# A change to a kernel

A Trainium2 kernel in Tile. Each change is traced through the code before it is run; then its result is given, and at the end why.

## The inputs

From the reference program:

~~~python
D_MODEL = 2048
BATCH = 1
SEQ = 1024
DEPTH = 1
PLE_DIM = 256
D_MIX = D_MODEL
D_GLA = D_MIX // 2
D_SB = D_MIX - D_GLA
GLA_HEADS = 4
GLA_DK = (D_GLA // 2) // GLA_HEADS
GLA_DV = D_GLA // GLA_HEADS
GLA_GATE_RANK = 16
GLA_TAU = 16.0
GLA_CHUNK = 64
SB_HEADS = 8
SB_DH = D_SB // SB_HEADS
SB_BLOCK = 128
EPS = 1e-6
GLA_QK = GLA_HEADS * GLA_DK
SPLITS = [GLA_QK, GLA_QK, D_GLA, D_GLA, GLA_GATE_RANK, D_SB, D_SB, D_SB, D_SB]
D_IN = sum(SPLITS)
kernel_name = "hybrid_gla_stickbreaking_parallel_heads"
_drawn_inputs = setup_inputs
def setup_inputs(seed: int = 0) -> dict:
    key = jax.random.key(seed)
    ks = jax.random.split(key, 12)
    f32 = jnp.float32
    x = jax.random.normal(ks[0], (BATCH, SEQ, D_MODEL), f32)
    p = jax.random.normal(ks[1], (DEPTH, BATCH, SEQ, PLE_DIM), f32)
    g_pre = 1.0 + 0.02 * jax.random.normal(ks[2], (DEPTH, D_MODEL), f32)
    w_in = jax.random.normal(ks[3], (DEPTH, D_MODEL, D_IN), f32) * D_MODEL ** -0.5
    w_a2 = jax.random.normal(ks[4], (DEPTH, GLA_GATE_RANK, GLA_QK), f32) * GLA_GATE_RANK ** -0.5
    b_a = 0.1 * jax.random.normal(ks[5], (DEPTH, GLA_QK), f32)
    g_gla_head = 1.0 + 0.02 * jax.random.normal(ks[6], (DEPTH, GLA_DV), f32)
    w_out = jax.random.normal(ks[7], (DEPTH, D_MIX, D_MODEL), f32) * D_MIX ** -0.5
    g_post = 1.0 + 0.02 * jax.random.normal(ks[8], (DEPTH, D_MODEL), f32)
    w_ple_gate = jax.random.normal(ks[9], (DEPTH, D_MODEL, D_MODEL), f32) * D_MODEL ** -0.5
    b_ple_gate = 0.02 * jax.random.normal(ks[10], (DEPTH, D_MODEL), f32)
    w_ple_proj = jax.random.normal(ks[11], (DEPTH, PLE_DIM, D_MODEL), f32) * PLE_DIM ** -0.5
    return {"x": x, "p": p, "g_pre": g_pre, "w_in": w_in, "w_a2": w_a2, "b_a": b_a,
            "g_gla_head": g_gla_head, "w_out": w_out, "g_post": g_post,
            "w_ple_gate": w_ple_gate, "b_ple_gate": b_ple_gate, "w_ple_proj": w_ple_proj}
def setup_inputs(seed=0):
    import zlib
    import numpy as np
    out = dict(_drawn_inputs(seed))
    spreads = {}
    factors = {}
    for name, (base, spread) in spreads.items():
        noise = np.random.default_rng([zlib.crc32(name.encode()), seed]).standard_normal(out[name].shape)
        drawn = base * np.exp(spread * noise) if base else spread * noise
        out[name] = __import__('jax').numpy.asarray(drawn.astype(out[name].dtype))
    for name, factor in factors.items():
        out[name] = (out[name] * factor).astype(out[name].dtype)
    return out
~~~

## The kernel

This version passes the check below.

~~~python
from collections import deque
import functools
import heapq
import itertools
import numpy as np
import concourse.bass as bass
from concourse import mybir
from concourse._compat import with_exitstack
F32 = mybir.dt.float32
F32R = mybir.dt.float32r
U8 = mybir.dt.uint8
U16 = mybir.dt.uint16
AF = mybir.ActivationFunctionType
ALU = mybir.AluOpType
P = 128
D = 2048
T = 1024
HT = 512
KT = D // P
HALVES = (0, 1)
GLA_HEADS = 4
SB_HEADS = 8
DK = 128
TAU = 16.0
EPS = 1e-6
PLE = 256
LEVELS = (64, 32, 16, 8, 4, 2, 1)
OFF_GQ, OFF_GK, OFF_GV, OFF_GG, OFF_LR = 0, 512, 1024, 2048, 3072
OFF_SQ, OFF_SK, OFF_SV, OFF_SG = 3088, 4112, 5136, 6160
def unit_offsets():
    offs = []
    for h in range(GLA_HEADS):
        offs += [OFF_GK + P * h, OFF_GQ + P * h, OFF_GV + 2 * P * h, OFF_GV + 2 * P * h + P]
    for h in range(SB_HEADS):
        offs += [OFF_SK + P * h, OFF_SQ + P * h, OFF_SV + P * h]
    offs += [OFF_GG + P * n for n in range(8)]
    offs += [OFF_SG + P * n for n in range(8)]
    return offs
N_UNITS = len(unit_offsets())
GATE0 = 40
EARLY_GATES = 4
LATE_SOLO = 2
SOLO = 3
RATE_GLA = 1.0
W0, W1, W2 = 3, 6, 1
RATE_SB = 0.9
W3 = 10
V_MID, V_END, VW = ("X", "X"), ("E", "E"), 3
L1, L2, PERIOD = 8, 8, 5
D0, D1, D2 = 42, 10, 5
@with_exitstack
def layer(ctx, tc, xT, w_in, w_lr, w_a2, b_a, g_pre, g_head, w_out, g_post,
          w_g, b_g, w_p, pT, ident, masks, sel_in, out):
    nc = tc.nc
    V, A, G, PE = nc.vector, nc.scalar, nc.gpsimd, nc.tensor
    dma = nc.sync.dma_start
    dma2 = nc.sync.dma_start
    const = ctx.enter_context(tc.tile_pool(name="const", bufs=1))
    act = ctx.enter_context(tc.tile_pool(name="act", bufs=1))
    wpool = ctx.enter_context(tc.tile_pool(name="w", bufs=4))
    dram = ctx.enter_context(tc.tile_pool(name="dram", bufs=1, space=bass.MemoryType.DRAM))
    psum = ctx.enter_context(tc.tile_pool(name="psum", bufs=1, space=bass.MemoryType.PSUM))
    serial = [0]
    def nm(base):
        serial[0] += 1
        return f"{base}_{serial[0]}"
    def ps(tag):
        bufs = {"dn": 4, "z": 2, "t": 1, "o": 1}[tag]
        return psum.tile([P, HT], F32, tag=tag, name=nm(tag), bufs=bufs)
    def load_const(ap, dt=F32):
        t = const.tile(list(ap.shape), dt, name=nm("c"))
        dma(t, ap)
        return t
    def mm(o, lhsT, rhs, start, stop):
        PE.matmul(o, lhsT, rhs, start=start, stop=stop)
    def f(t):
        return t.bitcast(F32)
    A.preload_act_table_set("natural_log_exp_and_others")
    gpre_s = load_const(g_pre)
    ones_r = const.tile([P, P], F32R, name="ones_r")
    def split(hi, lo, src, eng=None):
        A.activation(hi, src, AF.Copy)
        (eng or V).tensor_tensor(lo, src, f(hi), op=ALU.subtract)
    def raw_tile():
        return wpool.tile([P, HT], F32, tag="raw", name=nm("raw"), bufs=2)
    new_raw = [raw_tile]
    turn_raw = [0]
    lo_eng = [V]
    def wload(src):
        n = src.shape[-1]
        with tc.high_priority(offset=700):
            raw = new_raw[turn_raw[0] % len(new_raw)]()
            turn_raw[0] += 1
            hi = wpool.tile([P, HT], F32R, tag="hi", name=nm("hi"))
            lo = wpool.tile([P, HT], F32R, tag="lo", name=nm("lo"))
            dma(raw[:, :n], src)
            split(hi[:, :n], lo[:, :n], raw[:, :n], lo_eng[turn_raw[0] % len(lo_eng)])
        return hi, lo
    def act_pair(hf, k):
        return (act.tile([P, HT], F32R, tag=f"h{hf}_{k}", name=nm("ah")),
                act.tile([P, HT], F32R, tag=f"l{hf}_{k}", name=nm("al")))
    def dense(wsrc, acts, halves, evac):
        out_ps = {hf: ps("dn") for hf in halves}
        for q in range(KT // 4):
            hi, lo = wload(wsrc[q])
            for kk in range(4):
                k = 4 * q + kk
                sl = slice(kk * P, (kk + 1) * P)
                for hf in halves:
                    ah, al = acts[hf][k]
                    mm(out_ps[hf], hi[:, sl], ah, k == 0, False)
                    mm(out_ps[hf], lo[:, sl], ah, False, False)
                    mm(out_ps[hf], hi[:, sl], al, False, k == KT - 1)
                if k < KT - 1:
                    step()
        for hf in halves:
            with tc.high_priority(offset=300):
                evac(hf, out_ps[hf])
        step()
    urgent, jobs = deque(), deque()
    rate = [0.0, 0.0]
    def advance(queue):
        while queue:
            if next(queue[0], None) is not None:
                return True
            queue.popleft()
        return False
    def step():
        advance(urgent)
        rate[0] += rate[1]
        while rate[0] >= 1.0:
            rate[0] -= 1.0
            advance(jobs)
    def column_sums(z, src, hi, lo):
        split(hi, lo, src)
        mm(z, ones_r, hi, True, False)
        mm(z, ones_r, lo, False, True)
    def rsqrt_mean(acc, n, dst, new):
        z = ps("z")
        column_sums(z, acc, new(F32R), new(F32R))
        a, y, t = new(), new(), new()
        V.tensor_scalar(a, z, 1.0 / n, EPS, op0=ALU.mult, op1=ALU.add)
        A.activation(y, a, AF.Ln)
        A.activation(y, y, AF.Exp, scale=-0.5)
        V.tensor_tensor(t, y, y, op=ALU.mult)
        V.tensor_tensor(t, t, a, op=ALU.mult)
        V.tensor_scalar(t, t, -0.5, 1.5, op0=ALU.mult, op1=ALU.add)
        V.tensor_tensor(dst, y, t, op=ALU.mult)
    def new_rstd(hf):
        return const.tile([P, HT], F32, tag=f"rstd{hf}", name=nm("rstd"))
    rstd = {}
    def U(n):
        return [w_in[n, q] for q in range(4)]
    x_act = {hf: [None] * KT for hf in HALVES}
    acc = {}
    lr_ps = {0: ps("t"), 1: ps("o")}
    first = [{hf: ps("dn") for hf in HALVES} for _ in range(2)]
    with tc.tile_pool(name="start", bufs=1) as sp:
        ones = sp.tile([P, P], F32, name="ones")
        V.memset(ones, 1.0)
        V.tensor_copy(ones_r, ones)
        warm = ps("z")
        for _ in range(14):
            mm(warm[:, :P], ones, ones, True, True)
        lr_raw = sp.tile([P, KT, 16], F32, name="lr_raw")
        lr_w = sp.tile([P, KT, 32], F32, name="lr_w")
        dma(lr_raw, w_lr)
        G.memset(lr_w, 0.0)
        V.tensor_tensor(lr_w[:, :, :16], lr_raw,
                        gpre_s.rearrange("p (k o) -> p k o", o=1).to_broadcast([P, KT, 16]), op=ALU.mult)
        raws = {hf: [] for hf in HALVES}
        for q in range(4):
            w = [wload(w_in[n, q]) for n in range(2)]
            for kk in range(4):
                k = 4 * q + kk
                sl = slice(kk * P, (kk + 1) * P)
                for hf in HALVES:
                    raw = sp.tile([P, HT], F32, tag="xraw", name=nm("xraw"), bufs=12)
                    dma(raw, xT[hf, k])
                    raws[hf].append(raw)
                    ah, al = act_pair(hf, k)
                    x_act[hf][k] = (ah, al)
                    A.activation(ah, raw, AF.Copy, scale=gpre_s[:, k:k + 1])
                    V.scalar_tensor_tensor(al, raw, gpre_s[:, k:k + 1], f(ah), op0=ALU.mult,
                                           op1=ALU.subtract)
                    if k == 0:
                        acc[hf] = sp.tile([P, HT], F32, name=f"acc{hf}")
                        A.activation(acc[hf], raw, AF.Square)
                    else:
                        sq = sp.tile([P, HT], F32, tag=f"sq{hf}", name=nm("sq"), bufs=2)
                        A.activation(sq, raw, AF.Square)
                        (V if hf == 0 else G).tensor_tensor(acc[hf], sq, acc[hf], op=ALU.add)
                    for n in range(2):
                        mm(first[n][hf], w[n][0][:, sl], ah, k == 0, False)
                        mm(first[n][hf], w[n][1][:, sl], ah, False, False)
                        mm(first[n][hf], w[n][0][:, sl], al, False, k == KT - 1)
                    if kk == 3:
                        for g in range(4):
                            PE.matmul(lr_ps[hf][32 * g:32 * g + 32], lr_w[:, 4 * q + g], raws[hf][4 * q + g],
                                      start=q == 0, stop=q == 3, tile_position=(0, 32 * g))
        idn, gpost_s, bg_s, ba_s, ghead_s = (load_const(a) for a in (ident, g_post, b_g, b_a, g_head))
        with tc.high_priority(offset=1000):
            for hf in HALVES:
                rstd[hf] = new_rstd(hf)
                rsqrt_mean(acc[hf], D, rstd[hf],
                           lambda dt=F32: sp.tile([P, HT], dt, tag="rs", name=nm("rs"), bufs=5))
    o_d = [[dram.tile([P, HT], F32, name=f"o_d{n}_{hf}") for hf in HALVES] for n in range(KT)]
    og_d = [[dram.tile([P, HT], F32, name=f"og_d{n}_{hf}") for hf in HALVES] for n in range(KT)]
    with tc.tile_pool(name="att", bufs=1, reuse_waits="tile") as ap:
        BUFS = {"u": 12, "E": 2, "X": 2, "s": 2, "q": 1, "v": 1, "b": 1, "st": 2, "o": 1, "eb": 4}
        GLA_BUFS = {"a2": 1, "a2h": 1, "a2c": 1, "lr": 1, "kt": 1, "o2": 1, "mask": 1}
        SB_BUFS = {"E2": 2, "s2": 2}
        own = [tc.tile_pool(name="gla", bufs=1, reuse_waits="tile")]
        own.append(own[0].__enter__())
        def to_sb():
            own[0].__exit__(None, None, None)
            own[0] = tc.tile_pool(name="sb", bufs=1, reuse_waits="tile")
            own[1] = own[0].__enter__()
        def at(tag, shape=(P, HT), dt=F32):
            pool, bufs = (ap, BUFS[tag]) if tag in BUFS else (own[1], {**GLA_BUFS, **SB_BUFS}[tag])
            return pool.tile(list(shape), dt, tag=tag, name=nm(tag), bufs=bufs)
        lrT = at("lr", dt=F32R)
        mask_s = at("mask", (P, P + 512), U8)
        sel = at("E")
        dma(sel[:, :P + 2], sel_in)
        sel_r = at("X", (P, P), F32R)
        V.tensor_copy(sel_r, sel[:, :P])
        pick = const.tile([P, 2], F32, name="pick")
        V.tensor_copy(pick, sel[:, P:P + 2])
        mask_f = at("E")
        dma(mask_f, masks)
        V.tensor_copy(mask_s[:, P:], mask_f)
        V.tensor_copy(mask_s[:, :P], idn)
        def evac_plain(dst, scale=None):
            def go(hf, p):
                dst[hf] = at("u")
                if scale is None:
                    V.tensor_tensor(dst[hf], p, rstd[hf], op=ALU.mult)
                else:
                    V.scalar_tensor_tensor(dst[hf], p, scale, rstd[hf], op0=ALU.mult, op1=ALU.mult)
            return go
        def evac_turned(dst, parts):
            def go(hf, p):
                vt = at("v")
                V.tensor_tensor(vt, p, rstd[hf], op=ALU.mult)
                if parts == 1:
                    dst[hf] = at("u")
                else:
                    dst[hf] = (at("u", dt=F32R), at("u", dt=F32R))
                urgent.append(turn(vt, dst[hf], parts))
            return go
        def turn_by_dma(src, n, mid, tag):
            pl = at(mid, (P, 2 * n), U16)
            A.activation(pl.rearrange("p (two n) -> p two n", two=2),
                         src.bitcast(U16)[:, :2 * n].rearrange("p (n two) -> p two n", two=2), AF.Copy)
            tt = at(tag, (P, 2 * n), U16)
            nc.sync.dma_start(tt.rearrange("p (c t) -> p c t", t=P), pl, transpose=True)
            return tt.rearrange("p (two c t) -> p two c t", two=2, t=P)
        def turn(vt, dst, parts):
            w = turn_by_dma(vt, HT, V_MID[parts - 1], V_END[parts - 1])
            for _ in range(VW):
                yield 1
            full = dst if parts == 1 else at("o")
            V.tensor_copy(full.bitcast(U16).rearrange("p (c t two) -> p two c t", c=4, two=2), w)
            if parts == 2:
                split(*dst, full)
            yield 1
        def ch(t, c):
            return t[:, c * P:(c + 1) * P]
        def gla(h, kp, qp, vp):
            while urgent:
                yield 1
            a2, a2h, a2c = at("a2", (P, P)), at("a2h", (P, P), F32R), at("a2c", (P, P), F32R)
            dma2(a2, w_a2[:, h * P:(h + 1) * P])
            split(a2h, a2, a2)
            V.tensor_scalar(a2, a2, pick[:, 1:2], None, op0=ALU.mult)
            V.scalar_tensor_tensor(a2c, f(a2h), pick[:, 0:1], a2, op0=ALU.mult, op1=ALU.add)
            S = None
            for hf in HALVES:
                rows = slice(64 * hf, 64 * hf + 64)
                k, q = kp[hf], qp[hf]
                lg = ps("z")
                mm(lg, a2c[rows], lrT[rows], True, True)
                bias = ba_s[:, h:h + 1]
                b = at("b")
                V.tensor_scalar(b, lg, bias, 0.0, op0=ALU.add, op1=ALU.min)
                e = at("E")
                A.activation(e, lg, AF.Abs, bias=bias)
                A.activation(e, e, AF.Exp, scale=-1.0)
                A.activation(e, e, AF.Ln, bias=1.0)
                V.tensor_tensor(b, b, e, op=ALU.subtract)
                for c in range(4):
                    V.tensor_tensor_scan(ch(b, c), ch(b, c), ch(b, c), initial=0.0,
                                         op0=ALU.add, op1=ALU.bypass)
                sc = at("s")
                G.memset(sc, 0.0)
                qe = at("q")
                A.activation(qe, b, AF.Exp, scale=1.0 / TAU)
                b3 = b.rearrange("p (c t) -> p c t", c=4)
                eb = at("eb", (P, 4))
                V.tensor_copy(eb, qe[:, P - 1::P])
                ke = at("E")
                V.tensor_tensor(ke.rearrange("p (c t) -> p c t", c=4),
                                b3[:, :, P - 1:P].to_broadcast([P, 4, P]), b3, op=ALU.subtract)
                A.activation(ke, ke, AF.Exp, scale=1.0 / TAU)
                V.tensor_tensor(ke, ke, k, op=ALU.mult)
                G.tensor_tensor(qe, qe, q, op=ALU.mult)
                for _ in range(W0):
                    yield 1
                def cut(t, hl):
                    r = t.rearrange("p (n two h) -> p n two h", two=2, h=hl)
                    return r[:, :, 0, :], r[:, :, 1, :]
                def factors(hl):
                    n = HT // (2 * hl)
                    b_lo, b_hi = cut(b, hl)
                    ref = b_lo[:, :, hl - 1:hl].to_broadcast([P, n, hl])
                    e = at("E")
                    e_lo, e_hi = cut(e, hl)
                    V.tensor_tensor(e_lo, ref, b_lo, op=ALU.subtract)
                    V.tensor_tensor(e_hi, b_hi, ref, op=ALU.subtract)
                    A.activation(e, e, AF.Exp, scale=1.0 / TAU)
                    x = at("X")
                    x_lo, x_hi = cut(x, hl)
                    V.tensor_tensor(x_lo, e_lo, cut(k, hl)[0], op=ALU.mult)
                    V.tensor_tensor(x_hi, e_hi, cut(q, hl)[1], op=ALU.mult)
                    return x
                def upper(t, hl):
                    r = t.rearrange("p (c n two h) -> p c n two h", c=4, two=2, h=hl)
                    return r[:, :, :, 1, :]
                def mask(i, hl):
                    n = 64 // hl
                    m = mask_s[:, P + i * 64:P + (i + 1) * 64].rearrange("p (o n h) -> p o n h", o=1, h=hl)
                    return m.to_broadcast([P, 4, n, hl])
                def level(li, x):
                    hl = LEVELS[li]
                    z = ps("z")
                    n = P - hl
                    for c in range(4):
                        mm(z[:n, c * 64:(c + 1) * 64].rearrange("p (n h) -> p n h", h=hl), ch(x, c)[:, :n],
                           cut(ch(x, c), hl)[1], True, True)
                    V.copy_predicated(upper(sc[:n], hl), mask(li, hl)[:n],
                                      z[:n, :256].rearrange("p (c n h) -> p c n h", c=4, h=hl))
                def sums(src):
                    n = src.shape[-1]
                    hi, lo = at("X", dt=F32R), at("E", dt=F32R)
                    split(hi[:, :n], lo[:, :n], src)
                    return hi[:, :n], lo[:, :n]
                def add_up(hi, lo):
                    n = hi.shape[-1]
                    z = ps("z")
                    mm(z[:, :n], ones_r, hi, True, False)
                    mm(z[:, :n], ones_r, lo, False, True)
                    return z
                def prep_diag():
                    e = at("E")
                    V.tensor_tensor(e, k, q, op=ALU.mult)
                    return sums(e)
                def put_diag(x):
                    c4 = "p (c t) -> p c t"
                    V.copy_predicated(sc.rearrange(c4, c=4),
                                      mask_s[:, :P].rearrange(c4, c=1).to_broadcast([P, 4, P]),
                                      add_up(*x).rearrange(c4, c=4))
                def prep_one():
                    e = at("E", (P, 256))
                    b_lo, b_hi = (v[:, :, 0] for v in cut(b, 1))
                    V.tensor_tensor(e, b_hi, b_lo, op=ALU.subtract)
                    A.activation(e, e, AF.Exp, scale=1.0 / TAU)
                    V.tensor_tensor(e, e, cut(k, 1)[0][:, :, 0], op=ALU.mult)
                    V.tensor_tensor(e, e, cut(q, 1)[1][:, :, 0], op=ALU.mult)
                    return sums(e)
                def put_one(x):
                    z = add_up(*x)[:, :256].rearrange("p (c n h) -> p c n h", c=4, h=1)
                    V.copy_predicated(upper(sc, 1), mask(6, 1), z)
                def prep_two():
                    x_lo, x_hi = cut(factors(2), 2)
                    e = at("E")
                    e3 = e.rearrange("p (s n h) -> p s n h", s=2, h=2)
                    V.tensor_tensor(e3[:, 0], x_lo, x_hi, op=ALU.mult)
                    V.tensor_tensor(e3[:, 1], x_lo[:, :, ::-1], x_hi, op=ALU.mult)
                    return sums(e)
                def put_two(x):
                    z = add_up(*x).rearrange("p (s c n h) -> p s c n h", s=2, c=4, h=2)
                    V.copy_predicated(upper(sc, 2), mask(5, 2), z[:, 0])
                    V.copy_predicated(upper(sc, 2), mask(7, 2), z[:, 1])
                terms = [(prep_diag, put_diag)]
                for li in range(5):
                    terms.append((functools.partial(factors, LEVELS[li]), functools.partial(level, li)))
                terms += [(prep_two, put_two), (prep_one, put_one)]
                xs = [terms[0][0]()]
                for _ in range(W1):
                    yield 1
                tp = ps("t")
                for c in range(4):
                    PE.transpose(ch(tp, c), ch(ke, c), idn)
                ket = at("kt")
                A.activation(ket, tp, AF.Copy)
                for i in range(len(terms)):
                    if i + 1 < len(terms):
                        xs.append(terms[i + 1][0]())
                    for _ in range(W2 if i < 4 else 1):
                        yield 1
                    terms[i][1](xs[i])
                    yield 1
                ot = (at("o"), at("o2"))
                for pr in range(2):
                    op = ps("o").rearrange("p (v t) -> p v t", v=2)
                    for c in (2 * pr, 2 * pr + 1):
                        for dv in range(2):
                            reg = ch(op[:, dv], c % 2)
                            mm(reg, ch(vp[dv][hf], c), ch(sc, c), True, S is None)
                            if S is not None:
                                mm(reg, ch(S, dv), ch(qe, c), False, True)
                        if not (hf == 1 and c == 3):
                            ds = ps("t")
                            for dv in range(2):
                                mm(ch(ds, dv), ch(ket, c), ch(vp[dv][hf], c), True, True)
                            S1 = at("st", (P, 256))
                            if S is None:
                                A.activation(S1, ds[:, :256], AF.Copy)
                            else:
                                V.scalar_tensor_tensor(S1, S, eb[:, c:c + 1], ds[:, :256],
                                                       op0=ALU.mult, op1=ALU.add)
                            S = S1
                        yield 1
                    for dv in range(2):
                        A.activation(ot[dv][:, pr * 256:(pr + 1) * 256], op[:, dv], AF.Copy)
                sq = at("E")
                A.activation(sq, ot[0], AF.Square)
                sq2 = at("E")
                A.activation(sq2, ot[1], AF.Square)
                V.tensor_tensor(sq, sq, sq2, op=ALU.add)
                yield 1
                yield 1
                r = at("q")
                tags = iter("XEXEX")
                rsqrt_mean(sq, 256, r, lambda dt=F32: at(next(tags), dt=dt))
                for dv in range(2):
                    V.scalar_tensor_tensor(ot[dv], ot[dv], ghead_s[:, dv:dv + 1], r,
                                           op0=ALU.mult, op1=ALU.mult)
                    dma2(o_d[2 * h + dv][hf], ot[dv])
        def sb():
            scale = float(P) ** -0.5
            tick = [0]
            later = []
            def pause(n):
                for _ in range(n):
                    tick[0] += 1
                    while later and later[0][0] <= tick[0]:
                        heapq.heappop(later)[2]()
                    yield 1
            def at_tick(t, fn):
                heapq.heappush(later, (tick[0] + t, len(order), fn))
                order.append(0)
            order = []
            items = [(hf, pr, c0) for hf in HALVES for pr in range(2)
                     for c0 in range(HT * hf, -1, -HT)]
            for h in range(SB_HEADS):
                while h not in sb_ready or (h == 0 and urgent):
                    yield from pause(1)
                kp, qp, vp = sb_ready.pop(h)
                if h == 0:
                    to_sb()
                kh, kl, qs, carry, accum = {}, {}, {}, {}, {}
                for hf, tag in ((0, "b"), (1, "q")):
                    kh[hf] = at(tag, dt=F32R)
                    kl[hf] = at("u", dt=F32R)
                    split(kh[hf], kl[hf], kp[hf])
                    yield from pause(1)
                def query(hf, qi):
                    if (hf, qi) not in qs and qi < 4:
                        t = at("st", (P, 256), F32R)
                        split(t[:, :P], t[:, P:], ch(qp[hf], qi))
                        qs[hf, qi] = t
                    return qs.get((hf, qi))
                def scores(hf, qi, c0):
                    S = (4 * hf + qi + 1) * P
                    n = min(S, c0 + HT) - c0
                    z = ps("z")
                    t, kf = query(hf, qi), c0 // HT
                    mm(z[:, :n], t[:, :P], kh[kf][:, :n], True, False)
                    mm(z[:, :n], t[:, :P], kl[kf][:, :n], False, False)
                    mm(z[:, :n], t[:, P:], kh[kf][:, :n], False, True)
                    query(hf, qi + 1)
                    kq = at("X", (P, HT + 1))
                    tag = "E2" if qi % 2 else "E"
                    sg = at(tag)
                    A.activation(kq[:, :n], z[:, :n], AF.Sigmoid, scale=-scale)
                    A.activation(sg[:, :n], z[:, :n], AF.Sigmoid, scale=scale)
                    if c0 == HT * hf:
                        G.memset(kq[:, n:n + 1], 1.0)
                        for t, fill in ((kq, 1.0), (sg, 0.0)):
                            G.affine_select(out=t[:, n - P:n], in_=t[:, n - P:n],
                                            pattern=[[-1, P]], compare_op=ALU.is_gt,
                                            fill=fill, base=0, channel_multiplier=1)
                    else:
                        V.tensor_copy(kq[:, n:n + 1], carry[qi])
                    rev = kq[:, 0:n][:, ::-1]
                    V.tensor_tensor_scan(rev, rev, rev, initial=kq[:, n:n + 1],
                                         op0=ALU.mult, op1=ALU.bypass)
                    if c0 > 0:
                        carry[qi] = at("eb", (P, 4))[:, 0:1]
                        V.tensor_copy(carry[qi], kq[:, 0:1])
                    V.tensor_tensor(sg[:, :n], sg[:, :n], kq[:, 1:n + 1], op=ALU.mult)
                    return turn_by_dma(sg, n, "X", tag), n
                def turned(out, g, parts):
                    wt = at("v")
                    to = wt.bitcast(U16).rearrange("p (i j t two) -> p two i j t", i=2, j=2, two=2)
                    n = 0
                    for j, (w, wn) in enumerate(parts):
                        m = min(2, wn // P - 2 * g)
                        if m > 0:
                            V.tensor_copy(to[:, :, :m, j], w[:, :, 2 * g:2 * g + m])
                            n = max(n, 256 * (m - 1) + P * (j + 1))
                    wh, wl = at("s", dt=F32R), at("s2", dt=F32R)
                    split(wh[:, :n], wl[:, :n], wt[:, :n])
                    out.extend((wh, wl, n))
                def values(h, vp, accum, item, g, last, w):
                    hf, pr, c0 = item
                    if hf not in accum:
                        accum[hf] = ps("ot"[hf])
                    op, (wh, wl, n) = accum[hf], w
                    for i in range(2):
                        m = min(256, n - 256 * i)
                        reg = op[:, pr * 256:pr * 256 + m]
                        c = 2 * g + i
                        vh, vl = (ch(x, c) for x in vp[c0 // HT])
                        wi = slice(256 * i, 256 * i + m)
                        begin = c0 == HT * hf and c == 0
                        mm(reg, vh, wh[:, wi], begin, False)
                        mm(reg, vl, wh[:, wi], False, False)
                        mm(reg, vh, wl[:, wi], False, last and i == 1)
                    if last and pr == 1:
                        ot = at("o")
                        o4 = ot.rearrange("p (a j t) -> p a j t", a=2, j=2)
                        a4 = op.rearrange("p (a j t) -> p a j t", a=2, j=2)
                        for j in range(2):
                            A.activation(o4[:, :, j], a4[:, :, 1 - j], AF.Copy)
                        dma2(o_d[8 + h][hf], ot)
                for item in items:
                    hf, pr, c0 = item
                    rows = [scores(hf, 2 * pr, c0)]
                    yield from pause(1)
                    rows.insert(0, scores(hf, 2 * pr + 1, c0))
                    groups = rows[0][1] // 256
                    for g in range(groups):
                        w = []
                        at_tick(L1 + 2 * g, functools.partial(turned, w, g, rows))
                        at_tick(L1 + L2 + 2 * g, functools.partial(
                            values, h, vp, accum, item, g, c0 == 0 and g == groups - 1, w))
                    yield from pause(PERIOD)
            while later:
                yield from pause(1)
        sb_ready = {}
        def low_rank(hf):
            rows, rest = slice(64 * hf, 64 * hf + 64), slice(64 * hf + 32, 64 * hf + 64)
            t, hi, lo = at("v"), at("s", dt=F32R), at("s", dt=F32R)
            V.tensor_tensor(t, lr_ps[hf], rstd[hf], op=ALU.mult)
            split(hi, lo, t)
            for _ in range(W3):
                yield 1
            z = ps("z")
            mm(z, sel_r, hi, True, False)
            mm(z, sel_r, lo, False, True)
            A.activation(lrT[rows], z[rows], AF.Copy)
            V.tensor_tensor(lrT[rest], z[rest], f(lrT[rest]), op=ALU.subtract)
        rate[1] = RATE_GLA
        heads = [[{}, {}, {}, {}] for _ in range(GLA_HEADS)] + [[{}, {}, {}] for _ in range(SB_HEADS)]
        flat = [(h, i) for h, g in enumerate(heads) for i in range(len(g))]
        for u, (h, i) in enumerate(flat):
            dst = heads[h][i]
            if i == 1 and h < GLA_HEADS:
                ev = evac_plain(dst, float(DK) ** -0.5)
            elif i >= 2:
                ev = evac_turned(dst, 1 if h < GLA_HEADS else 2)
            else:
                ev = evac_plain(dst)
            if u < 2:
                for hf in HALVES:
                    with tc.high_priority(offset=1500):
                        dst[hf] = at("u")
                        A.activation(dst[hf], first[u][hf], AF.Copy, scale=1.0 if u == 0 else float(DK) ** -0.5)
                for hf in HALVES:
                    with tc.high_priority(offset=600):
                        V.tensor_tensor(dst[hf], dst[hf], rstd[hf], op=ALU.mult)
                if u == 1:
                    urgent.extend(low_rank(hf) for hf in HALVES)
            else:
                dense(U(u), x_act, HALVES, ev)
            if i == len(heads[h]) - 1:
                if h < GLA_HEADS:
                    jobs.append(gla(h, heads[h][0], heads[h][1], heads[h][2:]))
                else:
                    sb_ready[h - GLA_HEADS] = heads[h]
                    if h == GLA_HEADS:
                        jobs.append(sb())
                    rate[1] = RATE_SB if h > GLA_HEADS else rate[1]
        def early_gate(n):
            def go(hf, p):
                gu, ol = at("u"), at("u")
                dma2(ol, o_d[n][hf])
                V.tensor_tensor(gu, p, rstd[hf], op=ALU.mult)
                V.tensor_tensor(ol, ol, gu, op=ALU.mult)
                A.activation(gu, gu, AF.Sigmoid)
                V.tensor_tensor(ol, ol, gu, op=ALU.mult)
                dma2(og_d[n][hf], ol)
            return go
        for n in range(EARLY_GATES):
            dense(U(GATE0 + n), x_act, HALVES, early_gate(n))
        while urgent or jobs:
            advance(urgent) or advance(jobs)
        own[0].__exit__(None, None, None)
    with tc.tile_pool(name="gates", bufs=1, reuse_waits="tile") as gp:
        oA = [None] * KT
        def evac_gate(n):
            def go(hf, p):
                gu = gp.tile([P, HT], F32, tag="gu", name=nm("gu"), bufs=2)
                gs = gp.tile([P, HT], F32, tag="gs", name=nm("gs"), bufs=2)
                ol = gp.tile([P, HT], F32, tag="ol", name=nm("ol"), bufs=2)
                dma2(ol, o_d[n][hf])
                V.tensor_tensor(gu, p, rstd[hf], op=ALU.mult)
                A.activation(gs, gu, AF.Sigmoid)
                V.tensor_tensor(ol, ol, gu, op=ALU.mult)
                if hf == 0:
                    o = gp.tile([P, HT], F32, name=f"oA{n}")
                    oA[n] = o
                else:
                    o = gp.tile([P, HT], F32, tag="oB", name=nm("oB"), bufs=2)
                V.tensor_tensor(o, gs, ol, op=ALU.mult)
                if hf == 1:
                    dma2(og_d[n][1], o)
            return go
        for n in range(EARLY_GATES, KT - LATE_SOLO):
            dense(U(GATE0 + n), x_act, HALVES, evac_gate(n))
        for n in range(EARLY_GATES):
            oA[n] = gp.tile([P, HT], F32, name=f"oA{n}")
            dma2(oA[n], og_d[n][0])
        for hf in HALVES:
            for n in range(KT - LATE_SOLO, KT):
                dense(U(GATE0 + n), x_act, (hf,), evac_gate(n))
        o_act = {hf: [None] * KT for hf in HALVES}
        for k in range(KT):
            o_act[0][k] = act_pair(0, k)
            split(*o_act[0][k], oA[k])
    with tc.tile_pool(name="mix", bufs=1, reuse_waits="tile") as mp:
        def mt(tag, bufs):
            return mp.tile([P, HT], F32, tag=tag, name=nm(tag), bufs=bufs)
        for k in range(KT):
            raw = mt("xr", 2)
            dma2(raw, og_d[k][1])
            o_act[1][k] = act_pair(1, k)
            split(*o_act[1][k], raw)
        h_act = {hf: [None] * KT for hf in HALVES}
        p_act = {hf: [] for hf in HALVES}
        def load_p(hf):
            for k in range(2):
                raw = mt("xr", 2)
                dma2(raw, pT[hf, k])
                hi = mp.tile([P, HT], F32R, tag="m", name=nm("ph"), bufs=KT)
                lo = mp.tile([P, HT], F32R, tag="m", name=nm("pl"), bufs=KT)
                split(hi, lo, raw)
                p_act[hf].append((hi, lo))
        def mixing(hf):
            m = [None] * KT
            state = []
            def evac(n):
                def go(hf, p):
                    m[n] = mt("m", KT)
                    A.activation(m[n], p, AF.Copy)
                    if not state:
                        state.append(mt("acc", 1))
                        A.activation(state[0], p, AF.Square)
                        return
                    sq = mt("sq", 2)
                    A.activation(sq, p, AF.Square)
                    V.tensor_tensor(state[0], sq, state[0], op=ALU.add)
                return go
            for n in range(KT):
                if (hf, n) == (0, 4):
                    new_raw[:] = [raw_tile, raw_tile, lambda: mt("raw2", 1)]
                dense([w_out[n, q] for q in range(4)], o_act, (hf,), evac(n))
            xr = []
            for k in range(KT):
                xr.append(act.tile([P, HT], F32, tag=f"l{hf}_{k}", name=nm("xr")))
                dma2(xr[k], xT[hf, k])
            r = new_rstd(hf)
            tags = iter(("sq", "tt", "tt", "sq", "sq"))
            def new(dt=F32):
                return mp.tile([P, HT], dt, tag=next(tags), name=nm("rs"), bufs=2)
            with tc.high_priority(offset=600):
                rsqrt_mean(state[0], D, r, new)
            for k in range(KT):
                t = m[k]
                V.scalar_tensor_tensor(t, t, gpost_s[:, k:k + 1], r, op0=ALU.mult, op1=ALU.mult)
                V.tensor_tensor(t, t, xr[k], op=ALU.add)
                h_act[hf][k] = act_pair(hf, k)
                split(*h_act[hf][k], t, G)
                if hf == 1 and k in (5, 9):
                    load_p(k // 9)
        for hf in HALVES:
            mixing(hf)
        done = {}
        def gated(n, hf, delay):
            wr = mp.tile([P, 256], F32, tag="wpr", name=nm("wpr"), bufs=2)
            wh = mp.tile([P, 256], F32R, tag="wph", name=nm("wph"), bufs=2)
            wl = mp.tile([P, 256], F32R, tag="wpl", name=nm("wpl"), bufs=2)
            with tc.high_priority(offset=400):
                dma2(wr, w_p[n])
                split(wh, wl, wr)
            for _ in range(delay):
                yield 1
            pw = ps("z")
            for k in range(2):
                sl = slice(k * P, (k + 1) * P)
                ah, al = p_act[hf][k]
                mm(pw, wh[:, sl], ah, k == 0, False)
                mm(pw, wl[:, sl], ah, False, False)
                mm(pw, wh[:, sl], al, False, k == 1)
            while (n, hf) not in done:
                yield 1
            p = done.pop((n, hf))
            g = mt("sq", 2)
            A.activation(g, p, AF.Sigmoid, bias=bg_s[:, n:n + 1])
            t = mt("tt", 2)
            V.tensor_tensor(t, pw, g, op=ALU.mult)
            hh, hl = h_act[hf][n]
            o = mt("xr", 2)
            V.tensor_tensor(o, f(hh), f(hl), op=ALU.add)
            V.tensor_tensor(o, o, t, op=ALU.add)
            dma2(out[hf, n], o)
            yield 1
        def last_unit(n, halves):
            for hf in halves:
                urgent.append(gated(n, hf, D0 if n == 0 and hf == 0 else D1 if len(halves) == 1 else D2))
            dense([w_g[n, q] for q in range(4)], h_act, halves,
                  lambda hf, p: done.__setitem__((n, hf), p))
        for n in range(KT):
            last_unit(n, (0,) if n < SOLO else HALVES)
        for n in range(SOLO):
            last_unit(n, (1,))
        while urgent:
            advance(urgent)
def units(w):
    n = w.shape[1] // P
    w = w.reshape(4, 4, P, n, P)
    return np.ascontiguousarray(w.transpose(3, 0, 2, 1, 4)).reshape(n, 4, P, 4 * P)
def columns(v):
    return np.ascontiguousarray(v.reshape(-1, P).T)
def kernel(x, p, g_pre, w_in, w_a2, b_a, g_gla_head, w_out, g_post, w_ple_gate, b_ple_gate,
           w_ple_proj):
    import concourse.bacc as bacc
    import concourse.tile as tile
    from concourse.bass_utils import run_bass_kernel_spmd
    def c(a):
        return np.ascontiguousarray(np.asarray(a))
    def tokens(a):
        k = a.shape[1] // P
        return c(a.T.reshape(k, P, 2, HT).transpose(2, 0, 1, 3))
    w = np.asarray(w_in)[0]
    wi = np.concatenate([w[:, o:o + P] for o in unit_offsets()], axis=1)
    a2 = np.asarray(w_a2)[0]
    a2 = np.concatenate([a2] * 8, axis=0)
    lvl = np.zeros((P, 8, 64), np.float32)
    j = np.arange(P)
    for li, hl in enumerate(LEVELS):
        m = ((j // (2 * hl))[:, None] == np.arange(64 // hl)[None, :]) & ((j % (2 * hl)) < hl)[:, None]
        lvl[:, li] = np.repeat(m, hl, axis=1)
    up = np.arange(64)
    lvl[:, 5] = j[:, None] == 4 * (up // 2) + up % 2
    lvl[:, 7] = j[:, None] == 4 * (up // 2) + 1 - up % 2
    eye = np.eye(P)
    ins = {
        "xT": tokens(np.asarray(x)[0]),
        "w_in": units(wi),
        "w_lr": c(w[:, OFF_LR:OFF_LR + 16].reshape(KT, P, 16).transpose(1, 0, 2)),
        "w_a2": c(a2),
        "b_a": columns(np.asarray(b_a)[0]),
        "g_pre": columns(np.asarray(g_pre)[0]),
        "g_head": columns(np.asarray(g_gla_head)[0]),
        "w_out": units(np.asarray(w_out)[0]),
        "g_post": columns(np.asarray(g_post)[0]),
        "w_g": units(np.asarray(w_ple_gate)[0]),
        "b_g": columns(np.asarray(b_ple_gate)[0]),
        "w_p": c(np.asarray(w_ple_proj)[0].reshape(2, P, KT, P).transpose(2, 1, 0, 3)).reshape(KT, P, 256),
        "pT": tokens(np.asarray(p)[0, 0]),
        "ident": eye.astype(np.float32),
        "masks": lvl.reshape(P, -1),
        "sel_in": np.concatenate([(j[:, None] % 16 == j % 16), j[:, None] % 32 < 16,
                                  j[:, None] % 32 >= 16], axis=1).astype(np.float32),
    }
    nc = bacc.Bacc("TRN2", target_bir_lowering=False, num_devices=1)
    args = {n: nc.dram_tensor(n, a.shape, mybir.dt.from_np(a.dtype), kind="ExternalInput").ap()
            for n, a in ins.items()}
    out = nc.dram_tensor("out", (2, KT, P, HT), F32, kind="ExternalOutput").ap()
    with tile.TileContext(nc) as tc:
        layer(tc, *args.values(), out)
    r = run_bass_kernel_spmd(nc, [ins], core_ids=[0])
    o = np.asarray(r.results[0]["out"])
    return np.ascontiguousarray(o.transpose(0, 3, 1, 2)).reshape(1, T, D)
~~~

## The check

Each version is built for the chip and then run in the instruction-level simulator with its race detector on. The run must end, and the outputs must be finite and agree with the reference within bounds. A version can fail by a data race, a semaphore race, a deadlock, NaN or inf, wrong values, a read of memory that it has not written, or a refusal by the build. The simulator fills memory that was never written with NaN and refuses most reads of bytes that still belong to an earlier tile. Tile gives a tile its slot at its first write; tiles of one tag take their slots in the order in which the code first writes them, while other ready work may be reordered; a deadlock over slots is found when the kernel is built. The race detector takes semaphore waits and drains, with what follows from them, as order. Queue order serves between TensorE's matmuls and transposes, except in the row-tile case below; on another engine it does not order a compute instruction's write after an earlier compute instruction's read, whatever the distance. It also counts as data races, when nothing orders them, two engines on one PSUM bank and 32-partition quadrant, reads included; two matmuls from different row tiles of one tiling mode into one bank and quadrant; and two Pool instructions in which different Q7 cores both read or both write the same 16 partitions, the cores being counted from each operand's start partition. A wait on an engine's compute instruction covers its earlier compute instructions. Most reads of SBUF or PSUM bytes last written under another tensor's name are refused, padding included.

## Change 1, to the kernel above

~~~diff
--- before.py
+++ after.py
@@ -164,17 +164,30 @@
             mm(warm[:, :P], ones, ones, True, True)
         lr_raw = sp.tile([P, KT, 16], F32, name="lr_raw")
         lr_w = sp.tile([P, KT, 32], F32, name="lr_w")
-        dma(lr_raw, w_lr)
         G.memset(lr_w, 0.0)
-        V.tensor_tensor(lr_w[:, :, :16], lr_raw,
+        def start_lr():
+            dma(lr_raw, w_lr)
+            V.tensor_tensor(lr_w[:, :, :16], lr_raw,
                         gpre_s.rearrange("p (k o) -> p k o", o=1).to_broadcast([P, KT, 16]), op=ALU.mult)
         raws = {hf: [] for hf in HALVES}
         for q in range(4):
-            w = [wload(w_in[n, q]) for n in range(2)]
+            w = [] if q == 0 else [wload(w_in[n, q]) for n in range(2)]
+            if q == 0:
+                for n in range(2):
+                    w.append((raw_tile(), wpool.tile([P, HT], F32R, tag="hi", name=nm("hi")),
+                              wpool.tile([P, HT], F32R, tag="lo", name=nm("lo"))))
+            def first_w(n, a, b):
+                raw, hi, lo = w[n]
+                dma(raw[:, a:b], w_in[n, 0][:, a:b])
+                split(hi[:, a:b], lo[:, a:b], raw[:, a:b])
             for kk in range(4):
                 k = 4 * q + kk
                 sl = slice(kk * P, (kk + 1) * P)
+                if k == 1:
+                    start_lr()
                 for hf in HALVES:
+                    if q == 0 and kk < 2:
+                        first_w(hf, kk * P, P if kk == 0 else HT)
                     raw = sp.tile([P, HT], F32, tag="xraw", name=nm("xraw"), bufs=12)
                     dma(raw, xT[hf, k])
                     raws[hf].append(raw)
@@ -191,9 +204,10 @@
                         A.activation(sq, raw, AF.Square)
                         (V if hf == 0 else G).tensor_tensor(acc[hf], sq, acc[hf], op=ALU.add)
                     for n in range(2):
-                        mm(first[n][hf], w[n][0][:, sl], ah, k == 0, False)
-                        mm(first[n][hf], w[n][1][:, sl], ah, False, False)
-                        mm(first[n][hf], w[n][0][:, sl], al, False, k == KT - 1)
+                        wh, wl = w[n][-2:]
+                        mm(first[n][hf], wh[:, sl], ah, k == 0, False)
+                        mm(first[n][hf], wl[:, sl], ah, False, False)
+                        mm(first[n][hf], wh[:, sl], al, False, k == KT - 1)
                     if kk == 3:
                         for g in range(4):
                             PE.matmul(lr_ps[hf][32 * g:32 * g + 32], lr_w[:, 4 * q + g], raws[hf][4 * q + g],
~~~

### Trace

**Step 1. The hunks.**
- Hunk 1a: `dma(lr_raw, w_lr)` and the multiply into `lr_w[:, :, :16]` move into `start_lr()`. `G.memset(lr_w, 0.0)` stays in place.
- Hunk 1b: for `q == 0`, `w` holds triples `(raw, hi, lo)` of wpool tags "raw" (bufs 2), "hi" and "lo" (bufs 4), allocated with no write. For q ≥ 1, `wload` gives pairs as before.
- Hunk 1c: `first_w(n, a, b)` loads columns a:b of `w_in[n, 0]` into `raw` and splits them into `hi` and `lo`.
- Hunk 1d: `start_lr()` is called at `k == 1`.
- Hunk 1e: inside the `hf` loop, `first_w(hf, kk * P, P if kk == 0 else HT)` runs for q = 0, kk < 2. The half index serves as the unit index.
- Hunk 2: the matmuls take `wh, wl = w[n][-2:]`. The PSUM tiles `first[n][hf]` (tag "dn", 4 banks) and the start/stop flags are unchanged.

**Step 2. Does `w[n][-2:]` select the right tiles?** For a triple it yields `(hi, lo)`; for a pair from `wload` it yields the whole pair `(hi, lo)`. Both match the old `w[n][0]` and `w[n][1]`. `first_w` unpacks three values and is guarded by `q == 0`, the only trip where `w` holds triples.

**Step 3. Are the new operands legal?** `w_in[n, 0]` is [128, 512] fp32. The slices are 0:128 (512 bytes per partition) and 128:512 (1536 bytes per partition), contiguous in the last dimension. The DMA is fp32 to fp32, issued from the sync engine, with no cast. `split` issues an ACT Copy into F32R `hi` and, with `eng=None`, a DVE subtract into `lo`. All operands are in SBUF, start at partition 0, and begin at byte 0 or 512, which are multiples of 4. Nothing here breaks an engine or memory rule.

**Step 4. Does moving `start_lr` leave `lr_w` unwritten at its first read?** The only reader is `PE.matmul(lr_ps[hf][...], lr_w[:, 4 * q + g], ...)` under `if kk == 3`, first reached at k = 3. `start_lr()` is traced at k = 1, which occurs once (q = 0, kk = 1). The memset covers all 32 columns and is still traced before the multiply, so Tile records the write-after-write edge from GpSimd to DVE. `lr_raw` is written by the DMA one line before its reader. The condition `if k == 1` closes this question.

**Step 5. The q = 0 trips by hand.** The writer is `first_w(hf, ...)`, one call per `hf` trip. The readers are under `for n in range(2):` in the same `hf` trip, at columns `sl`.

| kk | hf | `first_w` writes | matmuls read |
|---|---|---|---|
| 0 | 0 | w[0] cols 0:128 | w[0] 0:128, w[1] 0:128 |
| 0 | 1 | w[1] cols 0:128 | w[0] 0:128, w[1] 0:128 |
| 1 | 0 | w[0] cols 128:512 | w[0] 128:256, w[1] 128:256 |
| 1 | 1 | w[1] cols 128:512 | w[0] 128:256, w[1] 128:256 |
| 2 | both | nothing | 256:384 of both units |
| 3 | both | nothing | 384:512 of both units |

The two calls per unit cover 0:128 and 128:512, so each tile is complete by the end of kk = 1. The trips kk = 2 and 3 therefore read only written bytes, and q = 1 to 3 use `wload`, which writes all 512 columns before returning.

**Step 6. Who writes `w[1]` before its first read?** In the trip kk = 0, hf = 0 the trace order is: `first_w(0, 0, 128)`, the x load and split, then three matmuls for n = 0, then for n = 1:
`mm(first[1][0], wh[:, 0:128], ah, True, False)`,
`mm(first[1][0], wl[:, 0:128], ah, False, False)`,
`mm(first[1][0], wh[:, 0:128], al, False, False)`.
Here `wh, wl` are the `hi` and `lo` of `w[1]`. They come from bare `wpool.tile(...)` calls. Their only writer is `split` inside `first_w(1, ...)`, and that call is first traced in the next trip, hf = 1. The old code had `wload(w_in[1, 0])` ahead of the `kk` loop; the change removes it for q = 0, and with it the read-after-write wait that these matmuls had on the ACT copy and the DVE subtract. No printed line writes these two tiles before the three reads.

**Step 7. What follows from that read?** Tile derives dependencies from trace order. The three matmuls have no earlier writer to wait on. The later `split` in `first_w(1, 0, 128)` is seen as a write after those reads and is placed behind them. So the read precedes the write on every schedule, which makes this a read of unwritten memory rather than an unordered pair of accesses. At this point in the kernel nothing has written those SBUF bytes under the names of these tiles: the "hi" and "lo" tags have had one tile each, those of `w[0]`, in other slots.

Tile gives a slot at the first write, so at this read the tiles have none yet. How the builder treats a read of such a tile is not in the printed lines, and the Trainium skill does not say. The build could stop there; the printed lines themselves show only the read before any write.

**Step 8. The second instance.** In kk = 1, hf = 0 the n = 1 matmuls read `w[1]` columns 128:256. Only columns 0:128 have been written; `first_w(1, 128, 512)` comes in the following trip. The tile has a slot by then, but these bytes are still unwritten. Both faults feed `first[1][0]`, the GLA head 0 query for half 0, whose k = 0 and k = 1 terms would be NaN were the run to continue.

**Step 9. Slots and space.** The two raw tiles of q = 0 fill both "raw" slots. They are first written in the order w[0], w[1] and released after the splits of kk = 1, which wait only on their own DMAs and, for `w[1]`, on earlier matmuls that need no raw slot. The `wload` calls of q = 1 then obtain them. "hi" and "lo" hold two tiles for q = 0 and two for q = 1 in four slots. No tag or size is added. These loads lose `high_priority(offset=700)` and skip the `turn_raw` increment; `new_raw` and `lo_eng` have length 1 in this phase, so the choice is unaffected, and the later three-entry rotation only shifts phase. No slot cycle appears.

**Step 10. Weighing.** The certain fault is that of step 6: the matmuls into `first[1][0]` at k = 0 read `hi` and `lo` of `w[1]` before `first_w(1, ...)` writes them, on every schedule. Step 8 repeats it one trip later. NaN in the outputs would only be a consequence further on. A refusal or stall at build time over the slotless tile is possible but rests on unseen behaviour. The forecast is a failure by a read of never-written memory.

Verdict before the run: it reads memory that it has not written, or goes out of bounds (chance of passing: 2 in 100).

### Result

The version read memory that it had not written, or went out of bounds.

~~~text
RuntimeError: Attempt to read data for sbuf tensor hi_13_107 (id: 15) accessed memory that's uninitialized
~~~

## Trying a fix

Step 6 already found this fault. Counting the `nm` calls (gpre 1, PSUM tiles 2 to 8, `w[0]` 9 to 11) makes `hi_13` the `hi` of `w[1]`, read before `first_w(1, 0, 128)`. Step 8's read needs the same cure: both units' pieces written before the first half's matmuls.

~~~diff
--- before.py
+++ after.py
@@ -187,6 +187,7 @@
                     start_lr()
                 for hf in HALVES:
-                    if q == 0 and kk < 2:
-                        first_w(hf, kk * P, P if kk == 0 else HT)
+                    if q == 0 and kk < 2 and hf == 0:
+                        for n in range(2):
+                            first_w(n, kk * P, P if kk == 0 else HT)
                     raw = sp.tile([P, HT], F32, tag="xraw", name=nm("xraw"), bufs=12)
                     dma(raw, xT[hf, k])
~~~

In the hf = 0 trip both units get columns 0:128 at kk = 0 and 128:512 at kk = 1, before any matmul that reads them. Four calls remain, each piece is written once, and no tile is added. Two raw slots and four hi and lo slots suffice as before. The remaining risk is a changed schedule, or the later raw rotation shifted by two skipped turns, exposing a slot wait; neither shows a cycle. Chance of passing: 91 in 100.

The patched version passed the check.

The pass confirms that both faults of steps 6 and 8 are gone in the simulator; the patched version was not run on a chip. It cures them: both units' pieces are traced before the first half's matmuls. It gives up a part of the change's interleaving: the pieces of `w[1]` are now issued ahead of the first half's x tile instead of between the two halves' x tiles. The move of `start_lr` was not tested alone.

## Why change 1 failed

Bytes that a matmul reads as `lhsT` or `rhs` must be written before their first read in trace order; the rule comes from the check's refusal of never-written memory and from the order of the code. In the original kernel the `wload` of both units ahead of the `kk` loop protected these matmuls.

A chip would be harmed too (not run): the k = 0 and k = 1 terms of `first[1][0]` would be computed from stale SBUF bytes.

The trace in hindsight. Step 6 decided it, on the table of step 5.

Step 7 left open how the builder treats a read of a tile that has no slot yet. The result settles it for this version: the run got as far as the simulator, which refused the read. The second fault, in step 8, is not shown by the message, since the run stopped at the first; the patched version does not have it, since `first_w(1, P, HT)` is now called in the hf = 0 trip of k = 1, ahead of that trip's matmuls.

To carry over. When a load is moved inside a loop and indexed by that loop's variable, tabulate for each trip which tiles and columns are written and which are read. The bytes that a trip reads must be written ahead of the read in trace order, in an earlier trip or earlier in the same trip, as in the patch.
